# A change to a kernel

A Trainium2 kernel in raw Bass. Each change is traced through the code before it is run; then its result is given, and at the end why.

## The inputs

From the reference program:

~~~python
D_MODEL = 1024
BATCH = 1
SEQ = 512
DEPTH = 2
MEM_LEN = 256
N_MIXERS = 2
X_HEADS = 4
X_HEAD_DIM = 64
X_WIDTH = X_HEADS * X_HEAD_DIM
MIX_WIDTH = D_MODEL - X_WIDTH
M_HEADS = 4
M_HEAD_DIM = MIX_WIDTH // M_HEADS
M_CHUNK = 64
CONV_W = 4
D_HEADS = 6
D_HEAD_DIM = MIX_WIDTH // (2 * D_HEADS)
Q_BLOCK = 128
ROPE_THETA = 10000.0
FFN_HIDDEN = ((-(-8 * D_MODEL // 3)) + 255) // 256 * 256
A_IN = 4 * MIX_WIDTH + 2 * M_HEADS + X_WIDTH
B_IN = 3 * MIX_WIDTH + X_WIDTH
N_A = (DEPTH + 1) // 2
N_B = DEPTH // 2
kernel_name = "hybrid_mlstm_diffattn_memxattn"
_drawn_inputs = setup_inputs
def setup_inputs(seed: int = 0) -> dict:
    key = jax.random.key(seed)
    ks = jax.random.split(key, 32)
    f32 = jnp.float32
    nrm = lambda k, shape, s: jax.random.normal(k, shape, f32) * s
    gain = lambda k, shape: 1.0 + 0.02 * jax.random.normal(k, shape, f32)
    x = jax.random.normal(ks[0], (BATCH, SEQ, D_MODEL), f32)
    mem = jax.random.normal(ks[1], (BATCH, MEM_LEN, D_MODEL), f32)
    offset = jax.random.randint(ks[2], (BATCH, 1), 0, 1024, dtype=jnp.int32)
    positions = offset + jnp.arange(SEQ, dtype=jnp.int32)[None, :]
    i_bias = 0.1 * jax.random.normal(ks[22], (N_A, M_HEADS), f32)
    f_bias = jnp.linspace(3.0, 6.0, M_HEADS, dtype=f32)[None, :] + 0.1 * jax.random.normal(ks[23], (N_A, M_HEADS), f32)
    return {
        "x": x,
        "mem": mem,
        "positions": positions,
        "norm1": gain(ks[3], (DEPTH, D_MODEL)),
        "w_out": nrm(ks[4], (DEPTH, D_MODEL, D_MODEL), D_MODEL ** -0.5),
        "xq_norm": gain(ks[5], (DEPTH, X_HEAD_DIM)),
        "xk_norm": gain(ks[6], (DEPTH, X_HEAD_DIM)),
        "mem_norm": gain(ks[7], (DEPTH, D_MODEL)),
        "w_mem_kv": nrm(ks[8], (DEPTH, D_MODEL, 2 * X_WIDTH), D_MODEL ** -0.5),
        "norm2": gain(ks[9], (DEPTH, D_MODEL)),
        "w_gate_up": nrm(ks[10], (DEPTH, D_MODEL, 2 * FFN_HIDDEN), D_MODEL ** -0.5),
        "w_down": nrm(ks[11], (DEPTH, FFN_HIDDEN, D_MODEL), FFN_HIDDEN ** -0.5),
        "a_w_in": nrm(ks[12], (N_A, D_MODEL, A_IN), D_MODEL ** -0.5),
        "a_conv_w": nrm(ks[13], (N_A, CONV_W, 2 * MIX_WIDTH), CONV_W ** -0.5),
        "a_conv_b": nrm(ks[14], (N_A, 2 * MIX_WIDTH), 0.02),
        "a_gate_b": jnp.concatenate([i_bias, f_bias], axis=-1),
        "a_head_norm": gain(ks[15], (N_A, M_HEADS, M_HEAD_DIM)),
        "b_w_in": nrm(ks[16], (N_B, D_MODEL, B_IN), D_MODEL ** -0.5),
        "b_q_norm": gain(ks[17], (N_B, D_HEAD_DIM)),
        "b_k_norm": gain(ks[18], (N_B, D_HEAD_DIM)),
        "b_lambda": nrm(ks[19], (N_B, 4, D_HEAD_DIM), 0.1),
        "b_subln": gain(ks[20], (N_B, 2 * D_HEAD_DIM)),
    }
def setup_inputs(seed=0):
    import zlib
    import numpy as np
    out = dict(_drawn_inputs(seed))
    spreads = {}
    factors = {'xq_norm': 8.0,
     'xk_norm': 8.0,
     'mem_norm': 8.0,
     'norm2': 2.951,
     'a_conv_b': 7.073,
     'a_head_norm': 4.744,
     'b_q_norm': 8.0,
     'b_k_norm': 8.0,
     'b_subln': 6.802}
    for name, (base, spread) in spreads.items():
        noise = np.random.default_rng([zlib.crc32(name.encode()), seed]).standard_normal(out[name].shape)
        drawn = base * np.exp(spread * noise) if base else spread * noise
        out[name] = __import__('jax').numpy.asarray(drawn.astype(out[name].dtype))
    for name, factor in factors.items():
        out[name] = (out[name] * factor).astype(out[name].dtype)
    return out
~~~

## The kernel

This version passes the check below. Parts that the changes do not touch are left out, as marked.

~~~python
import math
from contextlib import ExitStack
import concourse.bass as bass
import numpy as np
from concourse import mybir
F32 = mybir.dt.float32
F32R = mybir.dt.float32r
I32 = mybir.dt.int32
ALU = mybir.AluOpType
ACT = mybir.ActivationFunctionType
AX = mybir.AxisListType
P = 128
D = 1024
SEQ = 512
MEM = 256
KD = D // P
NT = SEQ // P
MT_TILES = MEM // P
MIX = 768
XW = 256
XH_DIM = 64
MH = 4
MHD = MIX // MH
VW = MHD + 1
CONV = 4
QKC = 2 * MIX // P
MC = MIX // P
FFN = 2816
HC = FFN // P
A_IN = 4 * MIX + 2 * MH + XW
B_IN = 3 * MIX + XW
GATE_COL = 4 * MIX
XQ_COL_A = 4 * MIX + 2 * MH
# ... lines 34 to 40 stand in the diff
N_CON = C_INV + 1
def constants():
    c = np.zeros((P, N_CON), np.float32)
    r = np.arange(P)
    c[:, C_ID:C_ID + P] = np.eye(P)
    c[:, C_BD:C_BD + P] = r[:, None] // 64 == r[None, :] // 64
    rot = np.zeros((P, P), np.float32)
    for j in range(P):
        rot[j + 32 if j % 64 < 32 else j - 32, j] = -1.0 if j % 64 < 32 else 1.0
    c[:, C_ROT:C_ROT + P] = rot
    c[:, C_NEG:C_NEG + P] = np.where(r[None, :] > r[:, None], -1e30, 0.0)
    c[:, C_BIG:C_BIG + P] = np.where(r[None, :] < r[:, None], 1e30, 0.0)
    for h in range(MH):
        c[h, C_SEL + h * P:C_SEL + (h + 1) * P] = 1.0
    for j in range(8):
        c[j, C_GSEL + j] = 1.0
# ... lines 57 to 59 left out
    return c
PROJ = (("q", 0), ("q", 1), ("v", 0), ("v", 1), ("m", 0), ("q", 2), ("m", 1), ("q", 3), ("m", 2), ("q", 4), ("m", 3),
        ("v", 2), ("q", 5), ("m", 4), ("q", 6), ("m", 5), ("v", 3), ("q", 7), ("m", 6), ("q", 8), ("m", 7), ("v", 4),
        ("q", 9), ("q", 10), ("q", 11), ("v", 5))
T_XA = len(PROJ)
T_O = T_XA + 2
T_OUT = [T_O + MC, 0]
SEG = [(0, 8), (8, 8), (16, 6)]
N_FFN = 2 * HC + KD * len(SEG)
T_FFN = [T_OUT[0] + KD, 0]
T_B = T_FFN[0] + N_FFN
T_XB = T_B + 3 * MC
T_OUT[1] = T_XB + 2
T_FFN[1] = T_OUT[1] + KD
N_TILES = T_FFN[1] + N_FFN
def at_tile(kind, i):
# ... lines 76 to 81 stand in the diff
    return T_FFN[layer] + sum(2 * n + KD for _, n in SEG[:s])
def tile_k(n):
    for layer in range(2):
        for s, (_, nh) in enumerate(SEG):
            down = seg_base(layer, s) + 2 * nh
            if down <= n < down + KD:
                return nh
    return 8
def hybrid_trunk(nc, x_t, mem_t, positions, wt, wg_cols, a_gate_b, b_lambda, prm_cols, con, out):
    ctx = ExitStack()
    with ctx:
        def sb(name, shape, dt=F32, scope=ctx):
            return scope.enter_context(nc.sbuf_tensor(name, shape, dt))
        def sem(name):
            return ctx.enter_context(nc.semaphore(name))
        PS = ctx.enter_context(nc.psum_tensor("PS", [P, 8, 512], F32))
# ... lines 98 to 100 left out
        Ah = sb("Ah", [P, 8, SEQ], F32R)
        Al = sb("Al", [P, 8, SEQ], F32R)
        w_raw = sb("w_raw", [P, RAW, 8, P])
        w_hi = sb("w_hi", [P, SPLIT, 8, P], F32R)
        w_lo = sb("w_lo", [P, SPLIT, 8, P], F32R)
        cn = sb("cn", [P, N_CON])
        ones = sb("ones", [P, P])
        gcol = sb("gcol", [P, N_PRM])
# ... lines 109 to 112 left out
        eps64 = sb("eps64", [P, 1])
        rinv = sb("rinv", [P, SEQ])
        acc = sb("acc", [P, SEQ])
        xk = sb("xk", [P, 2, 2, MEM])
        xv = sb("xv", [P, 2, MT_TILES, XW])
        lam = sb("lam", [P, 1])
        lame = sb("lame", [1, 4])
        lamv = sb("lamv", [1, 4, 64])
        lamw = sb("lamw", [1, 2, 64])
        ident = cn[:, C_ID:C_ID + P]
        bdiag = cn[:, C_BD:C_BD + P]
        rotm = cn[:, C_ROT:C_ROT + P]
        half_sel = bdiag[:, 0:P:64]
        neg_mask = cn[:, C_NEG:C_NEG + P]
        big_mask = cn[:, C_BIG:C_BIG + P]
        tmp = [sb(f"tmp{i}", [P, 516]) for i in range(8)]
# ... lines 129 to 134 stand in the diff
        rcA = sb("rcA", [P, 5, NT], scope=sA)
        rqA = sb("rqA", [P, 2, NT, 2], scope=sA)
        nmA = sb("nmA", [P, 16], scope=sA)
        rsA = sb("rsA", [P, 16], scope=sA)
        gb = sb("gb", [MH, 2], scope=sA)
        sM = ExitStack()
        mT = sb("mT", [P, KD, MEM], scope=sM)
        kv = sb("kv", [P, 2, 4, MEM], scope=sM)
        kvs = sb("kvs", [P, 512], scope=sM)
        rm = sb("rm", [P, MEM], scope=sM)
        wg_raw = sb("wg_raw", [P, KD, 8], scope=sM)
        wg = sb("wg", [P, KD, P], F32R, scope=sM)
        sM.close()
        SO = sb("SO", [P, MC, SEQ], scope=sA)
        xqA = sb("xqA", [P, 2, SEQ], scope=sA)
        WT = sb("WT", [P, 1280], scope=sA)
        sA.close()
        msq = QK[:, 8:12].rearrange("p a (n k) -> p (a n) k", k=KD)
# ... lines 153 to 175 left out
        w_in = [sem(f"w_in{i}") for i in range(RAW)]
# ... lines 177 to 187 left out
        w_split = sem("w_split")
        dense_done = sem("dense_done")
# ... lines 190 to 195 left out
        msum_done = sem("msum_done")
# ... lines 197 to 208 left out
        xsq = sem("xsq")
        xsq_used = sem("xsq_used")
        h_hi = sem("h_hi")
        h_ready = sem("h_ready")
        ss_done = sem("ss_done")
        std_done = sem("std_done")
        gsel_done = sem("gsel_done")
        lnf_done = sem("lnf_done")
        a_ready = sem("a_ready")
        at_done = sem("at_done")
        at_ready = sem("at_ready")
        conv_done = sem("conv_done")
        conv_step = sem("conv_step")
        qk_ready = sem("qk_ready")
        o_gate = sem("o_gate")
# ... lines 224 to 229 stand in the diff
        em_done = sem("em_done")
        wt_ready = sem("wt_ready")
        p_ready = sem("p_ready")
        num_done = sem("num_done")
        hsq = sem("hsq")
        hd2 = sem("hd2")
        hstd = sem("hstd")
        hrec = sem("hrec")
        hn_low = sem("hn_low")
        hn_high = sem("hn_high")
        ht_done = sem("ht_done")
        hout = sem("hout")
        mix_t = sem("mix_t")
        mix_hi = sem("mix_hi")
        mix_lo = sem("mix_lo")
# ... lines 245 to 279 left out
        bqr = sem("bqr")
        bkr = sem("bkr")
        bvt_done = sem("bvt_done")
        bv_ready = sem("bv_ready")
        bs_done = sem("bs_done")
        bmax = sem("bmax")
        bexp = sem("bexp")
        ba_ready = sem("ba_ready")
        bt_done = sem("bt_done")
        bat_ready = sem("bat_ready")
        bpv = sem("bpv")
        bosq = sem("bosq")
        bo_norm = sem("bo_norm")
        bo_turn = sem("bo_turn")
        bmix_hi = sem("bmix_hi")
        bmix_lo = sem("bmix_lo")
# ... lines 296 to 301 stand in the diff
            cuts = sorted({c * P, (c + 1) * P} | {h * MHD for h in range(MH) if c * P < h * MHD < (c + 1) * P})
            V_PIECE.append([(a // MHD, a % MHD, a - c * P, b - a) for a, b in zip(cuts, cuts[1:])])
        V_DONE = [sum(len(p) for p in V_PIECE[:c + 1]) for c in range(MC)]
        DONE_MC = (MH - 1) * MHD // P
        S_BANK = [2, 3, 6, 7]
        SS_BANK, XA_BANK = 7, 5
        CV_BANK = [5, 7]
        def flat(ap):
            return ap.rearrange("p a n -> p (a n)")
        def slots(ap, n):
            return [ap[:, i * n:(i + 1) * n] for i in range(ap.shape[1] // n)]
        t512 = [t[:, 0:SEQ] for t in tmp]
        X_SQ = [[t512[0], t512[2]], [t512[0], t512[1]]]
        X_P = [[slots(flat(QK[:, 6:10]), MEM), slots(flat(V[:])[:, 0:2048], MEM)],
               [slots(flat(PB[:])[:, 0:2048], MEM), slots(flat(QT[:]), MEM) + slots(flat(QR[:]), MEM)]]
        X_PT = [[t512[4:8], [QK[:, 10], QK[:, 11]] + slots(flat(V[:])[:, 2048:3072], SEQ)],
                [[ATB[:, k] for k in range(NT)], [QKP[:, i, j] for i in range(2) for j in range(2)]]]
# ... lines 319 to 324 stand in the diff
            def x_load(k):
                sp.dma_start(xT[:, k], x_t[:, k]).then_inc(x_in[k], 16)
            def q0_load(i):
                sp.dma_start(w_raw[:, 0, 2 * i:2 * i + 2], wt[0, :, 2 * i:2 * i + 2]).then_inc(q0_in[i], 16)
            def load(n):
                nk = tile_k(n)
                if n >= RAW:
                    sp.wait_ge(w_split, n - (RAW - 1))
                sp.dma_start(w_raw[:, n % RAW, 0:nk], wt[n, :, 0:nk]).then_inc(w_in[n % RAW], 16)
            x_load(0)
            q0_load(0)
            x_load(1)
            q0_load(1)
            x_load(2)
            x_load(3)
            q0_load(2)
# ... lines 341 to 355 left out
        def _(pool):
            nc.gpsimd.memset(ones[:], 1.0).then_inc(set_done, 1)
            nc.gpsimd.memset(epsc[:], EPS).then_inc(set_done, 1)
            nc.gpsimd.memset(hpi[:], math.pi / 2).then_inc(set_done, 1)
            nc.gpsimd.memset(eps64[:], XH_DIM * EPS).then_inc(set_done, 1)
            for i in range(4):
                w = slice(2 * i, 2 * i + 2)
                pool.wait_ge(q0_in[i], 16)
                nc.gpsimd.tensor_scalar(w_hi[:, 0, w], w_raw[:, 0, w], 0.0, 1.0, ALU.add, ALU.mult).then_inc(w_round, 1)
                pool.wait_ge(w_round, i + 1)
                nc.gpsimd.tensor_tensor(w_lo[:, 0, w], w_raw[:, 0, w], w_hi[:, 0, w].bitcast(F32),
                                        ALU.subtract).then_inc(w_split if i == 3 else q0_split, 1)
                if i == 0:
                    pool.wait_ge(wg_in, 16)
                    pool.wait_ge(wg_zero, 1)
                    nc.gpsimd.tensor_scalar(wg[:, :, 0:8], wg_raw[:], 0.0, 1.0, ALU.add, ALU.mult).then_inc(wg_round, 1)
                    pool.wait_ge(wg_round, 1)
# ... lines 373 to 387 stand in the diff
            def link(ins):
                link_n[0] += 1
                ins.then_inc(ach, 1)
                act.wait_ge(ach, link_n[0])
            act.dma_start(gcol[:], prm_cols).then_inc(prm_in, 16)
            act.dma_start(wg_raw[:], wg_cols).then_inc(wg_in, 16)
            act.dma_start(cn[:], con).then_inc(con_in, 16)
            with nc.allow_non_contiguous_dma(reason="eight gate biases, once"):
                act.dma_start(gb[:], a_gate_b.rearrange("a (g h) -> h (a g)", g=2)).then_inc(lam_in, 16)
            act.dma_start(lamv[:], b_lambda).then_inc(lam_in, 16)
            act.wait_ge(set_done, 4)
            nc.scalar.activation(rinv[:, 0:1], epsc[:], ACT.Sqrt)
            def x_square_0(k):
                dst = PS[:, XA_BANK] if k == 0 else tmp[6 + k % 2][:, 0:SEQ]
                if k >= 3:
                    act.wait_ge(xsq_used, k - 1)
                nc.scalar.activation(dst, xT[:, k], ACT.Square).then_inc(xsq, 1)
            act.wait_ge(prm_in, 16)
            for k in range(KD):
                act.wait_ge(x_in[k], 16)
                nc.scalar.activation(Hh[:, k], xT[:, k], ACT.Copy, scale=gcol[:, R_N1 + k:R_N1 + k + 1]).then_inc(h_hi, 1)
# ... lines 409 to 419 left out
            def x_chunk(k, grow):
# ... lines 421 to 423 left out
                nc.scalar.activation(Hh[:, k], xT[:, k], ACT.Copy,
                                     scale=gcol[:, grow + k:grow + k + 1]).then_inc(h_hi, 1)
            def x_std(i):
                act.wait_ge(ss_done, i + 1)
                nc.scalar.activation(rinv[:], PS[:, SS_BANK], ACT.Sqrt, scale=1.0 / D, bias=epsc[:]).then_inc(std_done, 1)
            def mem_hi(l):
                for k in range(KD):
                    nc.scalar.activation(flat(Ah[:, 4 * l:4 * l + 4])[:, k * MEM:(k + 1) * MEM],
                                         mT[:, k], ACT.Copy,
                                         scale=gcol[:, R_MN + 8 * l + k:R_MN + 8 * l + k + 1]).then_inc(mhi, 1)
            def first_tap(c):
                act.wait_ge(dense_free, at_tile("q", c) + 1)
                if c == 1:
                    act.wait_ge(mstd_done, 1)
                if c >= 2:
                    act.wait_ge(qk_ready, c - 1)
                nc.scalar.activation(PS[:, CV_BANK[c % 2]], tmp[2 + c % 2][:, 3:3 + SEQ], ACT.Identity,
                                     scale=gcol[:, R_CW + 3 * QKC + c:R_CW + 3 * QKC + c + 1],
# ... lines 442 to 448 stand in the diff
                    nc.scalar.activation(V[:, :, h * VW + at:h * VW + at + n],
                                         PS[:, 4].rearrange("p (t n) -> p t n", t=NT)[:, :, frm:frm + n],
                                         ACT.Copy).then_inc(v_ready, 1)
            def k_square(l):
                act.wait_ge(dense_free, at_tile("m", 4 * l + 1) + 1)
                if l == 1:
                    act.wait_ge(kn_ready, 1)
                nc.scalar.activation(kvs[:], flat(kv[:, l, 0:2]), ACT.Square).then_inc(ksq, 1)
            def k_std(l):
                act.wait_ge(kss, l + 1)
                nc.scalar.activation(kvs[:], PS[:, 3], ACT.Sqrt, scale=1.0 / XH_DIM, bias=epsc[:]).then_inc(kstd, 1)
            def mem_v_out(l):
                act.wait_ge(vtr, l + 1)
                nc.scalar.activation(flat(xv[:, l]), PS[:, 6], ACT.Copy).then_inc(vtr_out, 1)
            x_std(0)
            act.wait_ge(mem_in, 16)
# ... lines 465 to 535 left out
            def head_high(h):
                act.wait_ge(hrec, h + 1)
                for t in range(2, NT):
                    nc.scalar.activation(t512[4][:, (t - 2) * MHD:(t - 1) * MHD], PS[:, 5, (t - 2) * VW:(t - 2) * VW + MHD],
                                         ACT.Copy, scale=rcA[:, 3, t:t + 1]).then_inc(hn_high, 1)
            def cross_sq(l, c):
                act.wait_ge(dense_free, (T_XA, T_XB)[l] + c + 1)
                nc.scalar.activation(X_SQ[l][c], (xqA, xqB)[l][:, c], ACT.Square).then_inc(xq_sq, 1)
            def cross_std(l):
                act.wait_ge(xq_ss, l + 1)
                nc.scalar.activation(X_RQ[l][:], PS[:, XSS_BANK[l], 0:16].rearrange("p (a t h) -> p a t h", a=2, t=NT),
                                     ACT.Sqrt, bias=eps64[:]).then_inc(xq_std, 1)
            def out_gate(c0, c1):
                act.wait_ge(dense_free, T_O + c1)
                nc.scalar.activation(SO[:, c0:c1], SO[:, c0:c1], ACT.Sigmoid).then_inc(o_gate, 1)
# ... lines 551 to 557 stand in the diff
                    out_gate(0, DONE_MC)
                    mixer_hi(0, DONE_MC)
                head_num(h)
                if h == MH - 2:
                    cross_sq(0, 0)
                    cross_sq(0, 1)
                if h == MH - 1:
                    cross_std(0)
                head_std(h)
                head_high(h)
            def cross_exp(l, c):
                i = 2 * l + c
                for hd in range(2):
                    if hd == 1 and c == 1:
                        cross_p(l, 0)
                    for t in range(NT):
# ... lines 574 to 579 left out
            def cross_p(l, c):
                act.wait_ge(xrec, 2 * (2 * l + c) + 2)
                for t in range(NT):
                    p = X_P[l][c][4 + t]
                    r = 8 * c + 4 + t
                    nc.scalar.activation(p, p, ACT.Copy, scale=X_RS[l][:, r:r + 1]).then_inc(xp_second, 1)
            def cross_pt(l, c):
                i = 2 * l + c
                for j in range(4):
                    act.wait_ge(xpt_done, 4 * i + j + 1)
                    nc.scalar.activation(X_PT[l][c][j], PS[:, X_BANK[c] + j], ACT.Copy).then_inc(xpt_ready, 1)
            def cross_hi(l, c):
                act.wait_ge(xo_done, 2 * l + c + 1)
                nc.scalar.activation(Ah[:, MC + c], PS[:, X_BANK[c]], ACT.Copy).then_inc(xo_hi, 1)
# ... lines 594 to 599 left out
            out_gate(DONE_MC, MC)
            mixer_hi(DONE_MC, MC)
# ... lines 602 to 606 left out
            def ffn(l):
                n0 = l * HC
                for s, (h0, nh) in enumerate(SEG):
                    base = seg_base(l, s)
                    with act.Fori(0, nh) as i:
                        act.wait_ge(dense_free, i * 2 + (base + 1))
                        nc.scalar.activation(tmp[0][:, 0:SEQ], tmp[1][:, 0:SEQ], ACT.Silu).then_inc(silu_done, 1)
                        act.wait_ge(gu_ready, i + (n0 + h0 + 1))
                        nc.scalar.activation(Ah[:, bass.ds(i, 1)], tmp[3][:, 0:SEQ].rearrange("p (a n) -> p a n", a=1),
                                             ACT.Copy).then_inc(f_hi, 1)
# ... lines 617 to 648 left out
            def b_v(c):
# ... lines 650 to 652 left out
                nc.scalar.activation(VB[:, c % 2], PS[:, 2].rearrange("p (t n) -> p t n", t=NT), ACT.Copy).then_inc(bv_ready, 1)
# ... lines 654 to 664 left out
            def b_at(c, u):
# ... lines 666 to 669 left out
                nc.scalar.activation(ATB[:, 0:t + 1, t * P:(t + 1) * P],
                                     PS[:, 2 + u % 2, 0:(t + 1) * P].rearrange("p (a n) -> p a n", n=P),
                                     ACT.Copy).then_inc(bat_ready, 1)
# ... lines 673 to 680 left out
            def b_hi(c):
                act.wait_ge(bo_turn, c + 1)
                nc.scalar.activation(Ah[:, c], PS[:, 5], ACT.Copy, scale=gx[:, 2:3]).then_inc(bmix_hi, 1)
            b_sq(0)
            for c in range(MC):
# ... lines 686 to 690 left out
                if c + 1 == MC:
# ... lines 692 to 695 left out
                if c + 1 < MC:
# ... lines 697 to 704 left out
            b_osq(MC - 1)
            b_ostd(MC - 1)
            b_hi(MC - 1)
# ... lines 708 to 718 left out
        def _(dve):
# ... lines 720 to 724 left out
            def col(r):
                return gcol[:, r:r + 1]
# ... lines 727 to 736 left out
            for k in range(KD):
                dve.wait_ge(x_in[k], 16)
                dve.wait_ge(h_hi, k + 1)
                nc.vector.scalar_tensor_tensor(Hl[:, k], xT[:, k], col(R_N1 + k), Hh[:, k].bitcast(F32),
                                               ALU.mult, ALU.subtract).then_inc(h_ready, 1)
# ... lines 742 to 745 left out
            def mem_lo(l):
                for k in range(KD):
                    dve.wait_ge(mhi, 8 * l + k + 1)
                    lo, hi = (flat(A[:, 4 * l:4 * l + 4])[:, k * MEM:(k + 1) * MEM] for A in (Al, Ah))
                    nc.vector.scalar_tensor_tensor(lo, mT[:, k], col(R_MN + 8 * l + k), hi.bitcast(F32),
                                                   ALU.mult, ALU.subtract).then_inc(mg_ready, 1)
# ... lines 752 to 760 left out
            def x_chunk(k, grow):
# ... lines 762 to 765 left out
                nc.vector.scalar_tensor_tensor(Hl[:, k], xT[:, k], col(grow + k), Hh[:, k].bitcast(F32),
                                               ALU.mult, ALU.subtract).then_inc(h_ready, 1)
# ... lines 768 to 775 left out
            def scaled_out(n, dst):
                dve.wait_ge(dense_done, n + 1)
                nc.vector.tensor_tensor(dst, PS[0:dst.shape[0], bank_of(n)], rinv[0:dst.shape[0], :], ALU.mult).then_inc(dense_free, 1)
            def mem_out(i):
                n = at_tile("m", i)
                dve.wait_ge(dense_done, n + 1)
                nc.vector.tensor_tensor(kv[:, i // 4, i % 4], PS[:, bank_of(n), 0:MEM], rm[:], ALU.mult).then_inc(dense_free, 1)
# ... lines 783 to 787 left out
                if c >= 2:
                    dve.wait_ge(vT_done, c - 1)
                scaled_out(at_tile("v", c), tmp[4 + c % 2][:, 0:SEQ])
            def conv(c):
                raw, y = tmp[2 + c % 2], PS[:, CV_BANK[c % 2]]
                dve.wait_ge(dense_free, at_tile("q", c) + 1)
                dve.wait_ge(conv_first, c + 1)
                for tap in (2, 1, 0):
                    if tap < 2:
                        dve.wait_ge(conv_step, 2 * c + 2 - tap)
                    nc.vector.scalar_tensor_tensor(y, raw[:, tap:tap + SEQ], col(R_CW + tap * QKC + c), y, ALU.mult, ALU.add).then_inc(conv_step if tap else conv_done, 1)
            x_rinv(0)
            q_out(0)
            dve.wait_ge(g_done, 1)
            nc.vector.tensor_tensor(tmp[6][0:16, 0:SEQ], PS[0:16, 6], rinv[0:16, :], ALU.mult).then_inc(g_free, 1)
# ... lines 803 to 808 stand in the diff
            link(nc.vector.tensor_scalar(gx[:, 4:5], col(R_BK), 8.0, None, ALU.mult))
            nc.vector.tensor_copy(gx[:, 3:4], col(R_BQ)).then_inc(gx_ready, 1)
            dve.wait_ge(lam_in, 32)
            link(nc.vector.tensor_tensor(lamw[:], lamv[0:1, 0:4:2], lamv[0:1, 1:4:2], ALU.mult))
            nc.vector.tensor_reduce(lame[0:1, 0:2], lamw[:], AX.X, ALU.add).then_inc(lam_s, 1)
            mem_lo(0)
            conv(0)
            v_raw(1)
            dve.wait_ge(mstd_done, 1)
            link(nc.vector.reciprocal(rm[:], rm[:]))
            mem_out(0)
            conv(1)
            q_out(2)
            F, L = tmp[0][0:MH, 0:SEQ], tmp[1][0:MH, 0:SEQ]
            b_row, a_row = tmp[5][0:MH, 0:SEQ], tmp[6][0:MH, 0:SEQ]
            dve.wait_ge(lam_e, 1)
            nc.vector.scalar_tensor_tensor(lame[0:1, 0:1], lame[0:1, 2:3], LAMBDA_INIT, lame[0:1, 3:4],
                                           ALU.add, ALU.subtract).then_inc(lam_d, 1)
            dve.wait_ge(lnf_done, 1)
            link(nc.vector.scalar_tensor_tensor(L, F, 0.0, L, ALU.min, ALU.subtract))
# ... lines 829 to 831 left out
            link(nc.vector.scalar_tensor_tensor(a_row, PS[0:MH, 6], gb[:, 0:1], b_row, ALU.add, ALU.subtract))
# ... lines 833 to 882 left out
            def head_p(h):
                for s in range(NT):
                    dve.wait_ge(s_done, NT * h + s + 1)
# ... lines 886 to 894 left out
                d, d2, arg, r, ss = (rcA[:, i] for i in range(5))
                den = PS[:, 4:6, MHD:2 * VW:VW]
                half = d.rearrange("p (a b) -> p a b", a=2)
                link(nc.vector.scalar_tensor_tensor(half, den, -1.0, emT[:, :, h].rearrange("p (a b) -> p a b", a=2),
                                                    ALU.mult, ALU.max))
                link(nc.vector.tensor_tensor(half, half, den, ALU.max))
                link(nc.vector.tensor_scalar(d, d, 2.0 ** 57, EPS ** 0.5, ALU.min, ALU.mult))
                link(nc.vector.tensor_tensor(d2, d, d, ALU.mult))
                nc.vector.scalar_tensor_tensor(arg, ss, 1.0 / MHD, d2, ALU.mult, ALU.add).then_inc(hd2, 1)
                dve.wait_ge(hstd, h + 1)
                nc.vector.reciprocal(r, r).then_inc(hrec, 1)
                dve.wait_ge(hrec, h + 1)
                for t in range(2):
                    nc.vector.tensor_scalar(t512[3][:, t * MHD:(t + 1) * MHD], PS[:, 4, t * VW:t * VW + MHD], r[:, t:t + 1], None,
                                            ALU.mult).then_inc(hn_low, 1)
            def head_out(h):
# ... lines 911 to 917 stand in the diff
            def cross_rq(l):
                dve.wait_ge(xq_std, l + 1)
                link(nc.vector.reciprocal(X_RQ[l][:], X_RQ[l][:]))
            def mixer_out(c0, c1):
# ... lines 922 to 932 stand in the diff
                if h == MH - 1:
                    mixer_out(0, DONE_MC)
                scaled_out(*fill[2 * h])
                if h == MH - 1:
                    mixer_lo(0, DONE_MC)
                head_cols(h)
                if h == MH - 1:
                    scaled_out(*fill[2 * h + 1])
                    cross_rq(0)
                head_out(h)
                if h < MH - 1:
                    scaled_out(*fill[2 * h + 1])
            def cross_max(l, c, after=None):
                i = 2 * l + c
                nm = X_NM[l]
                for b in range(4):
# ... lines 949 to 966 left out
            def cross_lo(l, c):
                dve.wait_ge(xo_hi, 2 * l + c + 1)
                nc.vector.tensor_tensor(Al[:, MC + c], PS[:, X_BANK[c]], Ah[:, MC + c].bitcast(F32),
                                        ALU.subtract).then_inc(xo_ready, 1)
# ... lines 971 to 976 left out
            mixer_out(DONE_MC, MC)
            mixer_lo(DONE_MC, MC)
            cross_lo(0, 1)
            def x_add(n, k):
                dve.wait_ge(dense_done, n + 1)
                nc.vector.tensor_tensor(xT[:, k], xT[:, k], PS[:, bank_of(n)], ALU.add).then_inc(dense_free, 1)
# ... lines 983 to 991 left out
            def angle_step(k):
# ... lines 993 to 999 left out
                elif k == 3:
                    link(nc.vector.tensor_scalar(kk, kk, MAGIC, None, ALU.subtract))
# ... lines 1002 to 1005 left out
            def ffn(l, grow):
                n0 = l * HC
                for s, (h0, nh) in enumerate(SEG):
                    base = seg_base(l, s)
                    f0 = n0 + h0
                    with dve.Fori(0, nh) as i:
                        dve.wait_ge(dense_done, i * 2 + (base + 1))
                        nc.vector.tensor_tensor(tmp[1][:, 0:SEQ], PS[:, base % 2], rinv[:], ALU.mult).then_inc(dense_free, 1)
                        dve.wait_ge(dense_done, i * 2 + (base + 2))
# ... lines 1015 to 1020 left out
                        nc.vector.tensor_tensor(Al[:, bass.ds(i, 1)], one, Ah[:, bass.ds(i, 1)].bitcast(F32),
                                                ALU.subtract).then_inc(f_ready, 1)
# ... lines 1023 to 1027 left out
                    elif s + 1 < len(SEG):
                        with dve.Fori(0, KD // 2) as i:
                            for j in range(2):
                                dve.wait_ge(dense_done, i * 2 + (down + j + 1))
# ... lines 1032 to 1078 left out
            def b_prob(c, u):
# ... lines 1080 to 1082 left out
                w = slice(W_OFF[u], W_OFF[u] + (t + 1) * P)
# ... lines 1084 to 1086 left out
                nc.vector.scalar_tensor_tensor(PB[:, 0, w], PB[:, 0, w], rsB[:, j:j + 1], PB[:, 1, w], ALU.mult,
                                               ALU.subtract).then_inc(ba_ready, 1)
            def b_lo(c):
                dve.wait_ge(bmix_hi, c + 1)
                nc.vector.scalar_tensor_tensor(Al[:, c], PS[:, 5], gx[:, 2:3], Ah[:, c].bitcast(F32), ALU.mult,
                                               ALU.subtract).then_inc(bmix_lo, 1)
            for c in range(MC):
                n = T_B + 3 * (c + 1)
                last = c + 1 == MC
# ... lines 1096 to 1119 left out
                        dve.wait_ge(bvt_done, c)
                    scaled_out(n + 2, t512[2 + (c + 1) % 2])
            cross_rq(1)
            b_onorm(MC - 1)
            cross_max(1, 0, after=lambda b: b_lo(MC - 1) if b == 1 else None)
            cross_p(1, 0, 0)
            cross_max(1, 1, after=lambda b: cross_p(1, 0, 1) if b == 1 else None)
            cross_p(1, 1, 0)
            cross_p(1, 1, 1)
            cross_lo(1, 0)
            cross_lo(1, 1)
            x_phase(T_OUT[1], R_N2 + 8)
            x_rinv(3)
            ffn(1, None)
        @block.tensor
        def _(pe):
# ... lines 1136 to 1142 stand in the diff
                for k in range(nk):
                    if ready:
                        for s_, v_ in ready(k):
                            pe.wait_ge(s_, v_)
                    for j, (w, a) in enumerate(((w_hi, hi), (w_hi, lo), (w_lo, hi))):
                        last = mm(PS[:, bank, 0:n], w[:, sl, k], a(k), start=(k == 0 and j == 0), stop=(k == nk - 1 and j == 2))
                    if k == nk - 1:
                        last.then_inc(dense_done, 1)
                    if after:
                        after(k)
            def h_tile(n0, i=0, ready=None, after=None):
                tile(i, n0, lambda k: Hh[:, k], lambda k: Hl[:, k], ready=ready, after=after)
            def a_tile(n0, i=0, ready=None, nk=8, after=None):
                tile(i, n0, lambda k: Ah[:, k], lambda k: Al[:, k], nk=nk, ready=ready, after=after)
            def m_tile(i, after=None):
                l = i // 4
                def part(A):
                    return lambda k: A[:, 4 * l:4 * l + 4].rearrange("p a n -> p (a n)")[:, k * MEM:(k + 1) * MEM]
                tile(0, at_tile("m", i), part(Ah), part(Al), n=MEM, after=after,
                     ready=(lambda k: [(mg_ready, 8 * l + k + 1)]) if i % 4 == 0 else None)
            def k_ss(l):
# ... lines 1164 to 1168 left out
                mm(PS[:, 3], bdiag, kvs[:]).then_inc(kss, 1)
# ... lines 1170 to 1187 left out
            def x_ss(i):
                pe.wait_ge(xsq_used, KD * (i + 1))
                mm(PS[:, SS_BANK], ones[:], acc[:]).then_inc(ss_done, 1)
            pe.wait_ge(set_done, 3)
            for k in range(KD):
                pe.wait_ge(h_hi, k + 1)
                if k % 2 == 0:
                    pe.wait_ge(w_split if k == 6 else q0_split, 1 if k == 6 else k // 2 + 1)
                mm(PS[:, 0], w_hi[:, 0, k], Hh[:, k], start=k == 0, stop=False)
                mm(PS[:, 0], w_lo[:, 0, k], Hh[:, k], start=False, stop=False)
                pe.wait_ge(wg_ready, 1)
                mm(PS[:, 6], wg[:, k], Hh[:, k], start=k == 0, stop=False)
                pe.wait_ge(h_ready, k + 1)
                last = mm(PS[:, 0], w_hi[:, 0, k], Hl[:, k], start=False, stop=k == KD - 1)
                if k == KD - 1:
                    last.then_inc(dense_done, 1)
                last = mm(PS[:, 6], wg[:, k], Hl[:, k], start=False, stop=k == KD - 1)
# ... lines 1205 to 1215 left out
            mm(PS[0:MH, 6], cn[0:16, C_GSEL:C_GSEL + MH], tmp[6][0:16, 0:SEQ])
            mm(PS[0:MH, 3], cn[0:16, C_GSEL + MH:C_GSEL + 2 * MH], tmp[6][0:16, 0:SEQ]).then_inc(gsel_done, 1)
            pe.wait_ge(msum_done, 1)
            mm(PS[:, 7, 0:MEM], ones[:], rm[:]).then_inc(mss_done, 1)
# ... lines 1220 to 1237 left out
            mm(PS[:, 3, 2:4], rotm, gx[:, 3:5])
            mm(PS[:, 3, 0:1], ones[0:1, :], lame[0:1, 0:1]).then_inc(lam_b, 1)
# ... lines 1240 to 1263 left out
            def head_scores(h):
                f, (c, r) = FULL[h], HALF[h]
                if h == 0:
                    pe.wait_ge(v_ready, V_DONE[-1])
                    pe.wait_ge(v_ones, 1)
                    pe.wait_ge(at_ready, 1)
                    pe.wait_ge(qk_ready, QKC)
                    pe.wait_ge(dense_free, T_XA)
                    pe.wait_ge(vtr_out, 2)
                    pe.wait_ge(kn_ready, 2)
                else:
                    pe.wait_ge(hn_low, 2 * h)
                mm(PS[:, 4], cn[0:MH, C_SEL + h * P:C_SEL + (h + 1) * P], Mrow[:]).then_inc(mbc_done, 1)
                for s in range(NT):
                    o = PS[:, S_BANK[s], s * P:SEQ]
                    if h >= 1:
                        pe.wait_ge(p_ready, NT * (h - 1) + s + 1)
# ... lines 1281 to 1287 stand in the diff
                    pe.wait_ge(hn_high, 2 * h)
                for t in range(NT):
                    pe.wait_ge(p_ready, NT * h + t + 1)
                    for s in range(t + 1):
                        last = mm(PS[:, 4 + t // 2, (t % 2) * VW:(t % 2 + 1) * VW], WT[:, W_OFF[s] + (t - s) * P:W_OFF[s] + (t - s + 1) * P],
                                  V[:, s, h * VW:(h + 1) * VW], start=s == 0, stop=s == t)
                    if t % 2:
                        last.then_inc(num_done, 1)
            def head_turn(h, t):
                f, (c, r) = FULL[h], HALF[h]
                if t == 0:
                    pe.wait_ge(hn_low, 2 * h + 2)
                    pe.wait_ge(p_ready, NT * (h + 1))
                if t == 2:
                    pe.wait_ge(hn_high, 2 * h + 2)
                o = t512[3 + t // 2][:, (t % 2) * MHD:(t % 2 + 1) * MHD]
                full, half = f * P - h * MHD, c * P + r - h * MHD
                nc.tensor.transpose(PS[:, 6, t * P:(t + 1) * P], o[:, full:full + P], ident)
                last = mm(PS[r:r + 64, 7, t * P:(t + 1) * P], o[:, half:half + 64], ident)
                if t == NT - 1:
                    last.then_inc(ht_done, 1)
            def cross_ss(l, c, t):
# ... lines 1310 to 1317 left out
                last = mm(PS[:, XSS_BANK[l], j:j + 2], X_SQ[l][c][:, t * P:(t + 1) * P], half_sel)
                if c == 1 and t == NT - 1:
                    last.then_inc(xq_ss, 1)
            fill = [T_XA, T_XA + 1] + [T_O + c for c in range(MC)]
# ... lines 1322 to 1333 left out
            def cross_s(l, c, after=None):
                for b in range(4):
                    r = 64 * (b // 2)
                    for a in range(2):
                        t = 2 * (b % 2) + a
                        last = mm(PS[:, X_BANK[c] + b, a * MEM:(a + 1) * MEM], (xqA, xqB)[l][r:r + 64, c, t * P:(t + 1) * P],
# ... lines 1340 to 1352 left out
            def cross_pv(l, c):
                i = 2 * l + c
                for hd in range(2):
                    for mt in range(MT_TILES):
                        pe.wait_ge(xpt_ready, 4 * i + 2 * hd + mt + 1)
                        last = mm(PS[64 * hd:64 * hd + 64, X_BANK[c]], xv[:, l, mt, (2 * c + hd) * 64:(2 * c + hd + 1) * 64],
# ... lines 1359 to 1379 left out
            out_proj(0, lambda k: [(mix_lo, k + 1)] if k < MC else [(xo_ready, k - MC + 1)])
            def ffn(l):
                n0 = l * HC
                for s, (h0, nh) in enumerate(SEG):
# ... lines 1384 to 1392 left out
                    a_tile(down, nk=nh, ready=lambda k: [(f_ready, n0 + h0 + k + 1)])
                    a_tile(down + 1, nk=nh)
                    with pe.Fori(1, KD // 2) as i:
                        a_tile(down, i, nk=nh)
                        a_tile(down + 1, i, nk=nh)
# ... lines 1398 to 1402 left out
            def b_ss(c, a, t):
# ... lines 1404 to 1408 left out
                last = mm(PS[:, 6, j:j + 2], QS[:, a, t * P:(t + 1) * P], half_sel)
# ... lines 1410 to 1431 left out
            def b_s(c, u):
# ... lines 1433 to 1439 left out
                for hd in range(2):
                    r = 64 * hd
                    last = mm(PS[:, b + hd, 0:(t + 1) * P], QR[r:r + 64, 0, t * P:(t + 1) * P], QR[r:r + 64, 1, 0:(t + 1) * P])
# ... lines 1443 to 1453 left out
            def b_pv(c):
                pe.wait_ge(bat_ready, 4 * c + 4)
                for t in range(NT):
                    for k in range(t + 1):
                        last = mm(PS[:, 4, t * P:(t + 1) * P], ATB[:, k, t * P:(t + 1) * P], VB[:, c % 2, k], start=k == 0, stop=k == t)
                last.then_inc(bpv, 1)
            for c in range(MC):
# ... lines 1461 to 1490 left out
                if c + 1 < MC:
# ... lines 1492 to 1503 left out
            b_pv(MC - 1)
            def last_turn(b):
                for t in range(NT):
                    if b == 1:
                        b_oturn(MC - 1, t)
            pe.wait_ge(bat_ready, 4 * MC)
            pe.wait_ge(xq_std, 2)
            cross_s(1, 0, after=last_turn)
            pe.wait_ge(bmix_lo, MC)
# ... lines 1513 to 1518 left out
            out_proj(1, lambda k: [(bmix_lo, k + 1)] if k < MC else [(xo_ready, k - MC + 3)])
# ... lines 1520 to 1522 left out
def weight_tiles(w_out, w_mem_kv, w_gate_up, w_down, a_w_in, b_w_in):
    aw, bw = a_w_in[0], b_w_in[0]
    t = np.zeros((N_TILES, P, 8, P), np.float32)
    def put(n, w, r0, col):
        nk = tile_k(n)
        t[n, :, 0:nk] = w[r0:r0 + nk * P, col:col + P].reshape(nk, P, P).transpose(1, 0, 2)
# ... lines 1529 to 1533 left out
    for j in range(2):
        put(T_XA + j, aw, 0, XQ_COL_A + j * P)
    for j in range(MC):
        put(T_O + j, aw, 0, 3 * MIX + j * P)
    for c in range(MC):
# ... lines 1539 to 1583 left out
~~~

## The check

Each version is built for the chip and then run in the instruction-level simulator with its race detector on. The run must end, and the outputs must be finite and agree with the reference within bounds. A version can fail by a data race, a semaphore race, a deadlock, NaN or inf, wrong values, a read of memory that it has not written, or a refusal by the build. The simulator fills memory that was never written with NaN and refuses most reads of bytes that still belong to an earlier tile.

## Change 1, to the kernel above

~~~diff
--- before.py
+++ after.py
@@ -34,7 +34,7 @@
 LAMBDA_INIT = 0.8 - 0.6 * math.exp(-0.3 * 1)
 EPS = 1e-6
 RAW = 4
-SPLIT = 2
+SPLIT = 3
 R_N1, R_N2, R_MN, R_CW, R_CB, R_HN, R_SL, R_XQ, R_XK, R_BQ, R_BK = 0, 16, 32, 48, 96, 108, 114, 115, 117, 119, 120
 N_PRM = 121
 C_ID, C_BD, C_ROT, C_NEG, C_BIG, C_SEL, C_GSEL, C_INV = 0, 128, 256, 384, 512, 640, 640 + MH * P, 640 + MH * P + 8
@@ -76,6 +76,10 @@
     return PROJ.index((kind, i))
 def bank_of(n):
     return n % 3 if n < T_XA else n % 2
+def slot_of(n):
+    return n % SPLIT if n < T_XA else n % 2
+def used_for(n):
+    return n - 2 if n < T_XA else n - 1
 def freed_for(n):
     return n - 2 if n < T_XA else n - 1
 def seg_base(layer, s):
@@ -129,6 +133,7 @@
         sA = ExitStack()
         QK = sb("QK", [P, QKC, SEQ], scope=sA)
         V = sb("V", [P, NT, MH * VW], scope=sA)
+        KZ = sb("KZ", [P, 2, SEQ], scope=sA)
         Mrow = sb("Mrow", [MH, SEQ], scope=sA)
         amT = sb("amT", [P, 2, NT, MH], scope=sA)
         emT = sb("emT", [P, NT, MH], scope=sA)
@@ -224,6 +229,7 @@
         vT_done = sem("vT_done")
         v_ready = sem("v_ready")
         v_ones = sem("v_ones")
+        k_zero = sem("k_zero")
         mbc_done = sem("mbc_done")
         s_done = sem("s_done")
         dg_ready = sem("dg_ready")
@@ -296,6 +302,7 @@
         o_store = sem("o_store")
         FULL = [0, 2, 3, 5]
         HALF = [(1, 0), (1, 64), (4, 0), (4, 64)]
+        HALF_CHUNK = [1, 4]
         W_OFF = [0, 512, 896, 1152]
         V_PIECE = []
         for c in range(MC):
@@ -319,6 +326,8 @@
         X_BANK = [0, 4]
         XSS_BANK = [2, 1]
         X_NM, X_RS, X_RQ = [nmA, nmX], [rsA, rsX], [rqA, rqB]
+        MIXED = [QK[:, c] for c in range(MC)]
+        MIXED[1], MIXED[4] = QK[:, MC], KZ[:, 0]
         block = ctx.enter_context(nc.Block())
         @block.sync
         def _(sp):
@@ -373,15 +382,18 @@
                     nc.gpsimd.tensor_tensor(wg[:, :, 8:16], wg_raw[:], wg[:, :, 0:8].bitcast(F32),
                                             ALU.subtract).then_inc(wg_ready, 1)
             for n in range(1, N_TILES):
-                raw, sl, nk = n % RAW, n % SPLIT, tile_k(n)
+                raw, sl, nk = n % RAW, slot_of(n), tile_k(n)
                 pool.wait_ge(w_in[raw], (n // RAW + (raw > 0)) * 16)
                 if n >= SPLIT:
-                    pool.wait_ge(dense_done, n - SPLIT + 1)
+                    pool.wait_ge(dense_done, used_for(n))
                 nc.gpsimd.tensor_scalar(w_hi[:, sl, 0:nk], w_raw[:, raw, 0:nk], 0.0, 1.0, ALU.add,
                                         ALU.mult).then_inc(w_round, 1)
                 pool.wait_ge(w_round, n + 4)
-                nc.gpsimd.tensor_tensor(w_lo[:, sl, 0:nk], w_raw[:, raw, 0:nk],
-                                        w_hi[:, sl, 0:nk].bitcast(F32), ALU.subtract).then_inc(w_split, 1)
+                for i in range(0, nk, 2):
+                    w = slice(i, i + 2)
+                    lo = nc.gpsimd.tensor_tensor(w_lo[:, sl, w], w_raw[:, raw, w], w_hi[:, sl, w].bitcast(F32),
+                                                 ALU.subtract)
+                lo.then_inc(w_split, 1)
         @block.scalar
         def _(act):
             link_n = [0]
@@ -442,7 +454,13 @@
                                      bias=gcol[:, R_CB + c:R_CB + c + 1]).then_inc(conv_first, 1)
             def silu(c):
                 act.wait_ge(conv_done, c + 1)
-                nc.scalar.activation(QK[:, c], PS[:, CV_BANK[c % 2]], ACT.Silu).then_inc(qk_ready, 1)
+                y = PS[:, CV_BANK[c % 2]]
+                if c - MC in HALF_CHUNK:
+                    act.wait_ge(k_zero, 1)
+                    nc.scalar.activation(KZ[64:P, HALF_CHUNK.index(c - MC)], y[64:P], ACT.Silu)
+                    nc.scalar.activation(QK[0:64, c], y[0:64], ACT.Silu).then_inc(qk_ready, 1)
+                else:
+                    nc.scalar.activation(QK[:, c], y, ACT.Silu).then_inc(qk_ready, 1)
             def v_out(c):
                 act.wait_ge(vT_done, c + 1)
                 for h, at, frm, n in V_PIECE[c]:
@@ -551,7 +569,7 @@
             def mixer_hi(c0, c1):
                 for c in range(c0, c1):
                     act.wait_ge(mix_t, c + 1)
-                    nc.scalar.activation(Ah[:, c], QK[:, c], ACT.Copy).then_inc(mix_hi, 1)
+                    nc.scalar.activation(Ah[:, c], MIXED[c], ACT.Copy).then_inc(mix_hi, 1)
             for h in range(MH):
                 head_weights(h)
                 if h == MH - 1:
@@ -803,6 +821,9 @@
             q_out(1)
             dve.wait_ge(msq_done, 1)
             nc.vector.tensor_reduce(rm[:], msq, AX.X, ALU.add).then_inc(msum_done, 1)
+            dve.wait_ge(msum_done, 1)
+            nc.vector.memset(KZ[0:64], 0.0)
+            nc.vector.memset(QK[64:P, MC + 1:MC + 5:3], 0.0).then_inc(k_zero, 1)
             v_raw(0)
             link(nc.vector.tensor_tensor(gx[:, 0:2], gcol[:, R_XQ:R_XQ + 2], gcol[:, R_XK:R_XK + 2], ALU.mult))
             nc.vector.tensor_scalar(gx[:, 2:3], col(R_SL), 1.0 - LAMBDA_INIT, None, ALU.mult)
@@ -911,7 +932,7 @@
                 f, (c, r) = FULL[h], HALF[h]
                 dve.wait_ge(ht_done, h + 1)
                 nc.vector.tensor_scalar(QK[:, f], PS[:, 6], col(R_HN + f), None, ALU.mult).then_inc(hout, 1)
-                nc.vector.tensor_scalar(QK[r:r + 64, c], PS[r:r + 64, 7], gcol[r:r + 64, R_HN + c:R_HN + c + 1], None,
+                nc.vector.tensor_scalar(MIXED[c][r:r + 64], PS[r:r + 64, 7], gcol[r:r + 64, R_HN + c:R_HN + c + 1], None,
                                         ALU.mult).then_inc(hout, 1)
             dve.wait_ge(vtr_out, 2)
             fill = [(T_XA, xqA[:, 0]), (T_XA + 1, xqA[:, 1])] + [(T_O + c, SO[:, c]) for c in range(MC)]
@@ -922,11 +943,11 @@
                 dve.wait_ge(o_gate, 1 if c1 < MC else 2)
                 dve.wait_ge(hout, 2 * (MH if c1 == MC else MH - 1))
                 for c in range(c0, c1):
-                    nc.vector.tensor_tensor(QK[:, c], QK[:, c], SO[:, c], ALU.mult).then_inc(mix_t, 1)
+                    nc.vector.tensor_tensor(MIXED[c], MIXED[c], SO[:, c], ALU.mult).then_inc(mix_t, 1)
             def mixer_lo(c0, c1):
                 for c in range(c0, c1):
                     dve.wait_ge(mix_hi, c + 1)
-                    nc.vector.tensor_tensor(Al[:, c], QK[:, c], Ah[:, c].bitcast(F32), ALU.subtract).then_inc(mix_lo, 1)
+                    nc.vector.tensor_tensor(Al[:, c], MIXED[c], Ah[:, c].bitcast(F32), ALU.subtract).then_inc(mix_lo, 1)
             for h in range(MH):
                 head_diag(h)
                 head_p(h)
@@ -1136,7 +1157,7 @@
             def mm(out_, a, b, start=True, stop=True):
                 return nc.tensor.matmul(out_, a, b, start=start, stop=stop)
             def tile(i, n0, hi, lo, nk=8, step=2, ready=None, n=SEQ, after=None):
-                sl, bank = n0 % SPLIT, bank_of(n0)
+                sl, bank = slot_of(n0), bank_of(n0)
                 pe.wait_ge(w_split, i * step + (n0 + 1))
                 if n0 >= 3:
                     pe.wait_ge(dense_free, i * step + freed_for(n0))
@@ -1281,7 +1302,8 @@
                     if h >= 1 and s >= 2:
                         pe.wait_ge(hout, 2 * h)
                     mm(o, QK[:, MC + f, s * P:(s + 1) * P], QK[:, f, s * P:SEQ], stop=False)
-                    mm(o, QK[r:r + 64, MC + c, s * P:(s + 1) * P], QK[r:r + 64, c, s * P:SEQ], start=False).then_inc(s_done, 1)
+                    kz = KZ[:, HALF_CHUNK.index(c)] if r else QK[:, MC + c]
+                    mm(o, kz[:, s * P:(s + 1) * P], QK[:, c, s * P:SEQ], start=False).then_inc(s_done, 1)
             def head_pv(h):
                 pe.wait_ge(wt_ready, 7 * h + 7)
                 if h >= 1:
~~~

### Trace

1. Hunks in order.
 - `SPLIT` goes from 2 to 3, so `w_hi` and `w_lo` gain a slot each.
 - `slot_of` and `used_for` are added.
 - Buffer `KZ` [128, 2, 512] F32 is added in scope `sA`, then semaphore `k_zero`, `HALF_CHUNK` and `MIXED` (QK chunk 6 stands in for 1, KZ[:,0] for 4).
 - The Pool split uses `slot_of`, waits on `used_for`, and writes `w_lo` in two-k pieces.
 - `silu` for chunks 7 and 10 writes the upper half to KZ and the lower half to QK.
 - `mixer_hi`, `mixer_out`, `mixer_lo` and `head_out` go through `MIXED`.
 - DVE gains a wait and two memsets.
 - PE `tile` uses `slot_of`; the half-head score matmul contracts over 128 rows.

2. Slot reuse. `PROJ` has 26 entries, so T_XA = 26.
 - n = 1, 2: slots 1 and 2 are fresh. No wait is issued, since `n >= SPLIT` fails.
 - n = 3: slot 0, waits `dense_done` 1, so tile 0 is done. n = 13: slot 1, waits 11, so tiles 0..10 are done; the last user was 10.
 - n = 25: slot 1, waits 23, last user tile 22 done.
 - n = 26: slot 0, waits 25, so tiles 0..24 are done; the last user of slot 0 is 24. n = 27: slot 1, waits 26, last user 25 done. n = 28: slot 0, waits 27, last user 26 done.
 Does the seam from modulo 3 to modulo 2 skip a user? Slot 2's last tile is 23, and nothing later uses it. The Trainium skill's TensorE page says matmuls complete in program order, so `dense_done` counts whole tiles. The reuse is ordered.

3. The PE side reads `sl = slot_of(n0)` once, while `Fori` trips advance by `step=2`. The looped tiles all have n0 >= 26, where the slot is n % 2 and a step of 2 keeps it. Tile 0 is handled outside `tile` with slot 0, as Pool writes it.

4. Split pieces. `nk` is 8 or 6, so `range(0, nk, 2)` gives 4 or 3 whole pieces. Only the last one increments `w_split`. Could an earlier piece still be unwritten then? Every piece covers the same partitions, so each Q7 core handles its own share of all of them; the Trainium skill's TensorE page calls GPSIMD per-Q7 strict FIFO, and its GPSIMD page has an instruction complete when all eight cores' writes have drained. The last increment therefore follows the earlier pieces. `w_split` still rises once per tile, so `load(n)` waiting for `n - (RAW - 1)` and PE waiting for n + 1 keep their meaning. `w_hi` is guarded by `w_round, n + 4` (four increments from tile 0, then n).

5. Space. The split slots add 2 × 4096 bytes and KZ 4096, so 12288 per partition. Printed global buffers after the change: Ah and Al 32768, w_raw 16384, w_hi and w_lo 24576, cn 4644, ones 512, gcol 484, rinv and acc 4096, xk and xv 8192, lamv and lamw 1536, tmp 16512. That is 109704. xT, Hh and Hl, declared out of sight but used as 8 × 512 four-byte arrays, add 49152, for 158856. The sA part is QK 24576, V 12352, KZ 4096, Mrow 2048, small ones 472, then the larger of sM (8192+8192+2048+1024+256+4096 = 23808) and SO+xqA+WT (21504), for 67352. The sum is 226208 and a few small columns. Against 224 KiB, 229376 bytes, 3168 remain.
 The usual 208 KiB after scratch is 212992. Before the change the same sum is 213920, already above that in a version that builds, so on these sizes the full 16 KiB carveout cannot be what bounds it. The exact bound and the sB sizes are not in the printed lines, so a small risk of refusal stays.

6. Zeroing. `QK[64:P, MC+1:MC+5:3]` is 7:11:3, chunks 7 and 10, rows 64..127. Chunk 10 lies in `msq` = QK[:, 8:12]. Could the memset hit it before the reduction reads it? `dve.wait_ge(msum_done, 1)` stands between, and that increment is on the reduction itself. `KZ[0:64]` covers both KZ chunks. The first memset has no increment, but DVE is strict FIFO and `k_zero` sits on the second.

7. `silu` at c = 7: 7 - 6 = 1, index 0, so KZ[64:128, 0] and QK[0:64, 7]. At c = 10: index 1, KZ[64:128, 1] and QK[0:64, 10]. Both have 64 partitions starting at 64 or 0, with fp32 PSUM sources. `qk_ready` still rises once per chunk, on the second half, behind the KZ write on a FIFO engine. ACT waits on `k_zero` before that, so PE's `qk_ready, QKC` carries the zeros as well. The DVE memsets wait only on the mem statistics, already awaited there, so no cycle forms.

8. Scores. Head 0 (c=1, r=0): QK[:,7] has k in rows 0..63 and zeros below. Head 1 (r=64): KZ[:,0] has zeros above and k below. Head 2: QK[:,10]. Head 3: KZ[:,1]. Every row is written, and the other half of q is finite silu output, so the product adds exact zeros. Operands are [128,128] and [128, SEQ - s*128], legal fp32 SBUF.

9. Is q kept intact now that both halves are read? `head_out` no longer writes chunks 1 or 4.
 - Head 0 writes QK 0 and QK[0:64, 6]. Chunk 6 was head 0's full k, already consumed, as `ht_done` follows on the in-order PE.
 - Head 1's scores at s = 0, 1, which may overlap this, read 8, 2, KZ 0 and 1. That is disjoint.
 - Head 1 writes 2 and QK[64:128, 6]; head 2 reads 9, 3, 10, 4.
 - Head 2 writes 3 and KZ[0:64, 0]; head 3 reads 11, 5, KZ 1, 4. KZ 0 was last read by head 1.
 - Head 3 writes 5 and KZ[64:128, 0].

10. Mixer. DONE_MC = 576 // 128 = 4. `mixer_out(0, 4)` waits `hout` 6, so heads 0..2 are finished and QK 0, 6, 2, 3 are complete. `mixer_out(4, 6)` waits 8, covering KZ 0 and QK 5. X_P[0][0] occupies QK[:, 6:10]; does cross attention overwrite mixed chunk 1? ACT reads it in `mixer_hi(0, DONE_MC)` before its cross exponentials. DVE reads it in `mixer_lo(0, DONE_MC)` before `cross_max`, whose maxima those exponentials take through X_NM; the exact wait is left out. Chunk 4, needed after the cross phase, sits in KZ, outside X_P and X_PT.

11. No fault was met. The riskiest new access is mixed chunk 1 in QK[:,6], later covered by X_P; `mixer_lo(0, DONE_MC)` ahead of `cross_max` on DVE closes it as far as printed. The tight SBUF total and the unseen lines are the residual risk. The forecast is a pass.

Verdict before the run: it passes the check (chance of passing: 84 in 100).

### Result

The version passed the check.

## Why change 1 passed

A near version failed with a data race:

~~~text
RaceCondition: Single-core race (core 0)
WRITE(QK) without proper synchronization with prior op READ(QK) which is PE instruction #766, but this WRITE is only synchronized with PE instructions through #763.
Prior Instruction I-5538 :  PE Matmult out=[dt.float32@PS_set+1024:[[4096, 128], [1, 512]]] in=[dt.float32@QK_set+512:[[6144, 128], [1, 512]], dt.float32@KZ_set:[[1024, 128], [1, 128]]] start_tensor_calc=False stop_tensor_calc=True tile_size=(128, 128) tile_position=(0, 0)  update:S[s_done]++1
[cut]
~~~

From that version to this one:

~~~diff
--- before.py
+++ after.py
@@ -327,4 +327,6 @@
         XSS_BANK = [2, 1]
         X_NM, X_RS, X_RQ = [nmA, nmX], [rsA, rsX], [rqA, rqB]
+        MIXED = [QK[:, c] for c in range(MC)]
+        MIXED[1], MIXED[4] = QK[:, MC], KZ[:, 0]
         block = ctx.enter_context(nc.Block())
         @block.sync
@@ -568,5 +570,5 @@
                 for c in range(c0, c1):
                     act.wait_ge(mix_t, c + 1)
-                    nc.scalar.activation(Ah[:, c], QK[:, c], ACT.Copy).then_inc(mix_hi, 1)
+                    nc.scalar.activation(Ah[:, c], MIXED[c], ACT.Copy).then_inc(mix_hi, 1)
             for h in range(MH):
                 head_weights(h)
@@ -931,5 +933,5 @@
                 dve.wait_ge(ht_done, h + 1)
                 nc.vector.tensor_scalar(QK[:, f], PS[:, 6], col(R_HN + f), None, ALU.mult).then_inc(hout, 1)
-                nc.vector.tensor_scalar(QK[r:r + 64, c], PS[r:r + 64, 7], gcol[r:r + 64, R_HN + c:R_HN + c + 1], None,
+                nc.vector.tensor_scalar(MIXED[c][r:r + 64], PS[r:r + 64, 7], gcol[r:r + 64, R_HN + c:R_HN + c + 1], None,
                                         ALU.mult).then_inc(hout, 1)
             dve.wait_ge(vtr_out, 2)
@@ -942,9 +944,9 @@
                 dve.wait_ge(hout, 2 * (MH if c1 == MC else MH - 1))
                 for c in range(c0, c1):
-                    nc.vector.tensor_tensor(QK[:, c], QK[:, c], SO[:, c], ALU.mult).then_inc(mix_t, 1)
+                    nc.vector.tensor_tensor(MIXED[c], MIXED[c], SO[:, c], ALU.mult).then_inc(mix_t, 1)
             def mixer_lo(c0, c1):
                 for c in range(c0, c1):
                     dve.wait_ge(mix_hi, c + 1)
-                    nc.vector.tensor_tensor(Al[:, c], QK[:, c], Ah[:, c].bitcast(F32), ALU.subtract).then_inc(mix_lo, 1)
+                    nc.vector.tensor_tensor(Al[:, c], MIXED[c], Ah[:, c].bitcast(F32), ALU.subtract).then_inc(mix_lo, 1)
             for h in range(MH):
                 head_diag(h)
~~~

The change widens the half-head score read. The old second matmul of head 1 read `QK[r:r + 64, c, ...]`, rows 64 to 127 of chunk 1, while `head_out(0)` wrote rows 0 to 63 of that chunk. Disjoint rows protected the earlier passing kernel. The new read is `QK[:, c, s * P:SEQ]`, all 128 rows, and only `s >= 2` waits on `hout`, so at s = 0 and 1 nothing holds it apart from head 0's output.

The near version still wrote `QK[r:r + 64, c]`. Its message names the read: chunk 1 (`QK_set+512`) with `KZ_set` into bank 2 (`PS_set+1024`), which is head 1 at s = 0. The write it names only as QK; likely it is `head_out(0)`, whose `ht_done` wait covers PE through #763 and not #766.

Here `MIXED[1], MIXED[4] = QK[:, MC], KZ[:, 0]` sends the output elsewhere. Head 0 now writes chunk 6, its own consumed k, and heads 2 and 3 write `KZ[:, 0]`, last read by head 1. `mixer_hi`, `mixer_out` and `mixer_lo` follow through `MIXED`. The deciding rule comes from the message: a write must be ordered after every earlier read of its bytes. The message does not name `ht_done`; by the code a wait on it covers PE only up to the matmul that incremented it.

On a chip. No chip run of this version is shown, and a pass in the simulator leaves that open.

The trace in hindsight. The forecast was right. Step 9 decided it: `head_out` "no longer writes chunks 1 or 4", and head 1's early scores are listed against head 0's new targets, QK 0 and chunk 6. The slot counts of step 2 and the 226208-byte total of step 5 recount the same. Step 5 took the shapes of xT, Hh and Hl from their use, and step 10 leaned on a cross-exponential wait in left-out lines. The pass settles step 5's doubt about refusal for this build, and for the simulator the reuse of chunk 6.

To carry over. When a matmul's contraction is widened to all 128 rows by zero padding one operand, check who writes the newly read rows of the other operand, and whether that writer waits for this read or only for an earlier PE instruction.
